# A change to a kernel

A Trainium2 kernel in Tile. Each change is traced through the code before it is run; then its result is given, and at the end why.

## The inputs

From the reference program:

~~~python
D_MODEL = 2048
BATCH = 1
SEQ = 512
DEPTH = 1
CHUNK = 64
PLE_DIM = 256
EPS = 1e-6
ATT_HEAD_DIM = 64
ATT_WIDTH = D_MODEL // 2
ATT_HEADS = ATT_WIDTH // ATT_HEAD_DIM
BAND_CHUNKS = 9
MAX_REL_DIST = 256
GLA_HEADS = 4
GLA_WIDTH = D_MODEL // 2
GLA_DV = GLA_WIDTH // GLA_HEADS
GLA_KEY_WIDTH = GLA_WIDTH // 2
GLA_DK = GLA_KEY_WIDTH // GLA_HEADS
GLA_GATE_RANK = 16
GLA_GATE_TAU = 16.0
MIX_WIDTH = ATT_WIDTH + GLA_WIDTH
IN_SPLITS = (ATT_WIDTH, ATT_WIDTH, ATT_WIDTH,
             GLA_KEY_WIDTH, GLA_KEY_WIDTH,
             GLA_WIDTH, GLA_WIDTH,
             GLA_GATE_RANK)
IN_PROJ_WIDTH = sum(IN_SPLITS)
D_FF = 5632
CONV_WIDTH = 3
kernel_name = "hybrid_chunked_attn_gla_convffn_ple"
_drawn_inputs = setup_inputs
def setup_inputs(seed: int = 0) -> dict:
    key = jax.random.key(seed)
    ks = jax.random.split(key, 20)
    f32 = jnp.float32
    def nrm(k, shape, scale):
        return jax.random.normal(k, shape, f32) * scale
    def gain(k, shape):
        return 1.0 + 0.05 * jax.random.normal(k, shape, f32)
    return {
        "x": nrm(ks[0], (BATCH, SEQ, D_MODEL), 1.0),
        "p": nrm(ks[1], (DEPTH, BATCH, SEQ, PLE_DIM), 1.0),
        "norm_mix_w": gain(ks[2], (DEPTH, D_MODEL)),
        "w_in": nrm(ks[3], (DEPTH, D_MODEL, IN_PROJ_WIDTH), D_MODEL ** -0.5),
        "att_rel_bias": nrm(ks[4], (DEPTH, ATT_HEADS, 2 * MAX_REL_DIST + 1), 0.3),
        "w_gla_gate_up": nrm(ks[5], (DEPTH, GLA_GATE_RANK, GLA_KEY_WIDTH), GLA_GATE_RANK ** -0.5),
        "b_gla_gate": nrm(ks[6], (DEPTH, GLA_KEY_WIDTH), 0.5),
        "gla_norm_w": gain(ks[7], (DEPTH, GLA_DV)),
        "w_out": nrm(ks[8], (DEPTH, MIX_WIDTH, D_MODEL), MIX_WIDTH ** -0.5),
        "norm_ffn_w": gain(ks[9], (DEPTH, D_MODEL)),
        "w_ffn_up": nrm(ks[10], (DEPTH, D_MODEL, 2 * D_FF), D_MODEL ** -0.5),
        "w_ffn_conv": nrm(ks[11], (DEPTH, CONV_WIDTH, 2 * D_FF), CONV_WIDTH ** -0.5),
        "b_ffn_conv": nrm(ks[12], (DEPTH, 2 * D_FF), 0.02),
        "w_ffn_down": nrm(ks[13], (DEPTH, D_FF, D_MODEL), D_FF ** -0.5),
        "norm_ple_w": gain(ks[14], (DEPTH, D_MODEL)),
        "w_ple_gate": nrm(ks[15], (DEPTH, D_MODEL, D_MODEL), D_MODEL ** -0.5),
        "w_ple_proj": nrm(ks[16], (DEPTH, PLE_DIM, D_MODEL), PLE_DIM ** -0.5),
        "final_norm_w": gain(ks[17], (D_MODEL,)),
    }
def setup_inputs(seed=0):
    import zlib
    import numpy as np
    out = dict(_drawn_inputs(seed))
    spreads = {}
    factors = {'gla_norm_w': 2.707, 'b_ffn_conv': 4.21, 'norm_ple_w': 21.289, 'att_rel_bias': 3.219}
    for name, (base, spread) in spreads.items():
        noise = np.random.default_rng([zlib.crc32(name.encode()), seed]).standard_normal(out[name].shape)
        drawn = base * np.exp(spread * noise) if base else spread * noise
        out[name] = __import__('jax').numpy.asarray(drawn.astype(out[name].dtype))
    for name, factor in factors.items():
        out[name] = (out[name] * factor).astype(out[name].dtype)
    return out
~~~

## The kernel

This version passes the check below. Parts that the changes do not touch are left out, as marked.

~~~python
from contextlib import ExitStack
import concourse.bass as bass
import concourse.tile as tile
from concourse import mybir
from concourse.masks import make_identity
from concourse._compat import with_exitstack
F32 = mybir.dt.float32
F32R = mybir.dt.float32r
I32 = mybir.dt.int32
AF = mybir.ActivationFunctionType
ALU = mybir.AluOpType
P = 128
T = 512
D = 2048
KD = D // P
CHUNK = 64
NCH = T // CHUNK
TT = T // P
# ... lines 19 to 38 stand in the diff
    nc.gpsimd.memset(ones, 1.0)
    epst = cp.tile([P, 1], F32, name="epst")
    nc.gpsimd.memset(epst, EPS)
    warm = cp.tile([P, 1], F32, name="warm")
    nc.scalar.activation(warm, ones[:, 0:1], AF.Copy)
    pw = pa.tile([P, T], F32, tag="aux", name="pw")
    for _ in range(11):
        nc.tensor.matmul(pw[:, :P], ones, ones, start=True, stop=True)
# ... lines 47 to 62 stand in the diff
                between()
            c = slice(i * w, (i + 1) * w)
            nc.sync.dma_start(raw[:, c], src[:, c])
            nc.scalar.activation(hi[:, c], raw[:, c], AF.Copy)
            nc.vector.tensor_tensor(lo[:, c], raw[:, c], hi[:, c].bitcast(F32), ALU.subtract)
        return hi, lo
    def mm3(po, whi, wlo, act, start, stop):
        nc.tensor.matmul(po, whi, act[:, 0, :], start=start, stop=False)
        nc.tensor.matmul(po, whi, act[:, 1, :], start=False, stop=False)
        nc.tensor.matmul(po, wlo, act[:, 0, :], start=False, stop=stop)
    def proj(po, srcs, acts, name, order=None):
        nk = len(acts)
        order = list(order or range(nk))
        per = 8
        tiles = {}
        for i, kt in enumerate(order):
            h = kt // per
            if h not in tiles:
                tiles[h] = srcs[h] if isinstance(srcs[h], tuple) else wtile(srcs[h], f"{name}_{h}")
            hi, lo = tiles[h]
            o = (kt % per) * P
            mm3(po, hi[:, o:o + P], lo[:, o:o + P], acts[kt], i == 0, i == nk - 1)
    def split(dst, src):
        nc.scalar.activation(dst[:, 0, :], src, AF.Copy)
        nc.vector.tensor_tensor(dst[:, 1, :], src, dst[:, 0, :].bitcast(F32), ALU.subtract)
    def split_scaled(dst, src, col):
        nc.scalar.activation(dst[:, 0, :], src, AF.Copy, scale=col)
        nc.vector.scalar_tensor_tensor(dst[:, 1, :], src, col, dst[:, 0, :].bitcast(F32), ALU.mult, ALU.subtract)
    def sq_acc(src, first, cl=slice(0, T)):
        if first:
            nc.scalar.activation(acc[:, cl], src, AF.Square)
        else:
            s = tp.tile([P, T], F32, tag="sq", name="sq")[:, cl]
            nc.scalar.activation(s, src, AF.Square)
            nc.vector.tensor_tensor(acc[:, cl], acc[:, cl], s, ALU.add)
    def rstd_tok(parts, n, dst):
# ... lines 99 to 111 left out
        nc.vector.scalar_tensor_tensor(dst, t, 1.5, y, ALU.add, ALU.mult)
    def rstd_bc(rt):
        nt = rt.shape[1]
        dg = tp.tile([P, T], F32, tag="dg", name="dg", bufs=1)
        for t in range(nt):
            nc.vector.tensor_scalar(dg[:, t * P:(t + 1) * P], ident, rt[:, t:t + 1], None, ALU.mult)
        pb = psum_aux("pb")[:, :nt * P]
        nc.tensor.matmul(pb, ones, dg[:, :nt * P], start=True, stop=True)
        return pb
    def rstd_wide(sumsq, n, dst):
        c = sumsq.shape[1]
        ms = psum_aux("msw")[:, :c]
        nc.tensor.matmul(ms, ones, sumsq, start=True, stop=True)
        nc.scalar.activation(dst, ms, AF.Ln, scale=1.0 / n, bias=epst)
        a = tp.tile([P, T], F32, tag="nwa", name="nwa", bufs=1)[:, :c]
        t = tp.tile([P, T], F32, tag="dg", name="nwt", bufs=1)[:, :c]
        nc.vector.tensor_scalar(a, ms, 1.0 / n, EPS, ALU.mult, ALU.add)
        nc.scalar.activation(dst, dst, AF.Exp, scale=-0.5)
        nc.vector.tensor_tensor(t, dst, dst, ALU.mult)
        nc.vector.scalar_tensor_tensor(t, t, -0.5, a, ALU.mult, ALU.mult)
# ... lines 132 to 139 stand in the diff
    gnw = cols[:, 4 * KD + 4:4 * KD + 6]
    h1 = []
    def load_input(kt):
        if kt == 0:
            nc.sync.dma_start(cols, A["cols"])
        xt = xslot(kt, f"x0_{kt}")
        nc.sync.dma_start(xt, A["x"][kt])
        h = slot(kt, f"h1_{kt}")
        split_scaled(h, xt, nmix[:, kt:kt + 1])
        h1.append(h)
        return xt
    def vproj(src, V, start=False):
        for c in range(2):
            ps = [psum_mm(f"v{c}_{t}") for t in range(TT)]
            for kp in range(KD // 2):
                first = start and c == 0
                xs = []
                if first and kp > 0:
                    xs.append(load_input(2 * kp))
                hi, lo = wtile(src[c, kp], f"wv{c}_{kp}", 2 if first and kp < 2 else 1,
# ... lines 160 to 166 left out
                for j in range(2):
                    kt = 2 * kp + j
                    wh = hi[:, j * T:(j + 1) * T]
                    wl = lo[:, j * T:(j + 1) * T]
                    for t in range(TT):
                        sl = slice(t * P, (t + 1) * P)
                        nc.tensor.matmul(ps[t], h1[kt][:, 0, sl], wh, start=kt == 0, stop=False)
                        nc.tensor.matmul(ps[t], h1[kt][:, 0, sl], wl, start=False, stop=False)
                        nc.tensor.matmul(ps[t], h1[kt][:, 1, sl], wh, start=False, stop=kt == KD - 1)
            for t in range(TT):
                nc.scalar.activation(V[:, t, c * T:(c + 1) * T], ps[t], AF.Copy, scale=rtok[:, t:t + 1])
    def first_stats():
        rstd_tok([acc], D, rtok)
        nc.scalar.activation(rb, rstd_bc(rtok), AF.Copy)
    onorm = []
    def gate_block(j):
        pr = psum_mm("pr")
        proj(pr, [A["w_blk"][24 + j, i] for i in range(2)], h1, f"wr{j}")
        r = tp.tile([P, T], F32, tag="sq", name="r")
        nc.vector.tensor_tensor(r, pr, rb, ALU.mult)
# ... lines 187 to 195 stand in the diff
            causal = gp.tile([P, P], I32, name="causal")
            nc.gpsimd.memset(causal, 1)
            nc.gpsimd.affine_select(causal, causal, pattern=[[1, P]], compare_op=ALU.is_ge, fill=0, base=0, channel_multiplier=-1)
            attn_t = []
            for i in range(2):
                t = gp.tile([P, T], F32, name=f"attnT{i}")
                nc.gpsimd.memset(t, 0.0)
                attn_t.append(t)
            V = vp.tile([P, TT, 1024], F32, tag="V", name="Vg")
# ... lines 205 to 213 stand in the diff
            nc.scalar.activation(g3[:, :, 0:16], gl3, AF.Copy)
            nc.vector.tensor_tensor(g3[:, :, 16:32], gl3, g3[:, :, 0:16].bitcast(F32), ALU.subtract)
            plr = psum_mm("plr")
            for kt in range(KD):
                w = glh[:, kt * 32:kt * 32 + P]
                nc.tensor.matmul(plr, w, h1[kt][:, 0, :], start=kt == 0, stop=False)
                nc.tensor.matmul(plr, w, h1[kt][:, 1, :], start=False, stop=kt == KD - 1)
            lr = gp.tile([P, T], F32, name="lr")[0:32]
            nc.vector.tensor_tensor(lr, plr[0:32, :], rb[0:32, :], ALU.mult)
            def gt(name, tag, bufs=1, cols=T):
                return gp.tile([P, cols], F32, tag=tag, name=name, bufs=bufs)
            def gla_proj(hd):
                pz = psum_aux("pz")
# ... lines 227 to 229 left out
                nc.scalar.activation(e, pz, AF.Abs, bias=b)
                nc.scalar.activation(e, e, AF.Exp, scale=-1.0)
                nc.scalar.activation(e, e, AF.Ln, bias=1.0)
# ... lines 233 to 238 left out
                last = cs3[:, :, CHUNK - 1:CHUNK]
# ... lines 240 to 270 left out
            def gla_core(hd, eb, en, dd, dec2):
# ... lines 272 to 290 left out
                at = attn_t[hd % 2]
# ... lines 292 to 295 left out
                for t in range(TT - 1):
                    pu = psum_aux("pu")[:, 0:256]
# ... lines 298 to 306 left out
                for vb in range(2):
                    po = psum_aux("po")
                    for t in range(TT):
                        sl = slice(t * P, (t + 1) * P)
                        c0 = hd * 256 + vb * P
# ... lines 312 to 316 left out
                    if vb == 0:
                        nc.scalar.activation(s2, ov, AF.Square)
                    else:
                        s3 = tp.tile([P, T], F32, tag="sq", name="s3")
                        nc.scalar.activation(s3, ov, AF.Square)
                        nc.vector.tensor_tensor(s2, s2, s3, ALU.add)
                    o.append(ov)
                rg = gt("rg", "rg")
                rstd_wide(s2, 256, rg)
                for vb in range(2):
                    nc.vector.scalar_tensor_tensor(o[vb], o[vb], gnw[:, vb:vb + 1], rg, ALU.mult, ALU.mult)
                    onorm.append(o[vb])
            st = gla_proj(0)
            for hd in range(1, 4):
                nxt = gla_proj(hd)
                gla_core(hd - 1, *st)
                st = nxt
            gate_block(0)
            gate_block(1)
            gla_core(3, *st)
# ... lines 337 to 343 stand in the diff
                qf = ap.tile([P, T], F32, tag="qkf", name="qf")
                nc.vector.scalar_tensor_tensor(qf, pq, 0.125, rb, ALU.mult, ALU.mult)
                Q = [ap.tile([P, T], F32R, tag=f"Q{s}", name=f"Q{s}") for s in range(2)]
                for s in range(2):
                    a, z = s * 64, 64 - s * 64
                    nc.scalar.activation(Q[s][a:a + 64], qf[a:a + 64], AF.Copy)
                    nc.vector.tensor_tensor(Q[s][z:z + 64], qf[a:a + 64], Q[s][a:a + 64].bitcast(F32), ALU.subtract)
                return Q
            def att_k(b):
                pk = psum_mm("pka")
                proj(pk, [A["w_blk"][8 + b, i] for i in range(2)], h1, f"wka{b}")
                kf = ap.tile([P, T], F32, tag="qkf", name="kf")
                nc.vector.tensor_tensor(kf, pk, rb, ALU.mult)
                Kh = [ap.tile([P, T], F32R, tag=f"Kh{s}", name=f"Kh{s}") for s in range(2)]
                Kl = [ap.tile([P, T], F32R, tag=f"Kl{s}", name=f"Kl{s}") for s in range(2)]
                for s in range(2):
                    a, z = s * 64, 64 - s * 64
                    nc.scalar.activation(Kh[s][a:a + 64], kf[a:a + 64], AF.Copy)
                    nc.scalar.activation(Kh[s][z:z + 64], kf[a:a + 64], AF.Copy)
# ... lines 363 to 388 left out
            def att_transpose(probs):
                PT = []
                for s in range(2):
                    pt = ap.tile([P, TT, T], F32, tag=f"PT{s}", name=f"PT{s}")
# ... lines 393 to 402 left out
            def att_out(b, PT):
                py = psum_aux("py")
                for kt in range(TT):
                    for s in range(2):
                        c0 = (2 * b + s) * 64
                        nc.tensor.matmul(py[s * 64:(s + 1) * 64, kt * P:T], Va[:, kt, c0:c0 + 64], PT[s][:, kt, kt * P:T],
                                         start=kt == 0, stop=kt == TT - 1)
                y = xslot(b, f"ya{b}")
                nc.vector.tensor_copy(y, py)
                ya.append(y)
            vproj(A["w_v_a"], Va)
            probs = None
            for b in range(9):
# ... lines 416 to 418 left out
                    gate_block(2)
                if b > 0:
                    PT = att_transpose(probs)
                if b < 8:
                    Kh, Kl = att_k(b)
                else:
                    gate_block(3)
                if b > 0:
# ... lines 427 to 583 stand in the diff
    return np.ascontiguousarray(w.reshape(k // 1024, 8, P, m // P, P).transpose(3, 0, 2, 1, 4).reshape(m // P, k // 1024, P, 1024))
def _vblocks(w):
    import numpy as np
    return np.ascontiguousarray(w.reshape(KD // 2, 2, P, 2, T).transpose(3, 0, 2, 1, 4).reshape(2, KD // 2, P, 1024))
def _layout(x, p, norm_mix_w, w_in, att_rel_bias, w_gla_gate_up, b_gla_gate, gla_norm_w,
            w_out, norm_ffn_w, w_ffn_up, w_ffn_conv, b_ffn_conv, w_ffn_down,
            norm_ple_w, w_ple_gate, w_ple_proj, final_norm_w):
    import numpy as np
    c = np.ascontiguousarray
    cols = lambda v: c(v.reshape(-1, P).T)
    wi = w_in[0]
    a = {
        "x": c(x[0].T).reshape(KD, P, T),
        "p": c(p[0, 0].T).reshape(2, P, T),
# ... lines 598 to 600 left out
        "w_blk": _blocks(np.concatenate([wi[:, 0:2048], wi[:, 3072:4096], wi[:, 5120:6144]], axis=1)),
        "w_v_a": _vblocks(wi[:, 2048:3072]),
        "w_v_g": _vblocks(wi[:, 4096:5120]),
        "w_gate": c(wi[:, 6144:6160].reshape(KD, P, 16).transpose(1, 0, 2).reshape(P, KD * 16)),
        "w_out": _blocks(w_out[0]),
        "w_up": _blocks(w_ffn_up[0]),
        "conv": c(np.concatenate([w_ffn_conv[0], b_ffn_conv[0][None]], axis=0).reshape(4, 2 * FB, P).transpose(2, 1, 0)),
        "w_ple_gate": _blocks(w_ple_gate[0]),
# ... lines 609 to 618 stand in the diff
def kernel(**inputs):
    import numpy as np
    import concourse.bacc as bacc
    from concourse.bass_utils import run_bass_kernel_spmd
    arrays = _layout(**{k: np.asarray(v) for k, v in inputs.items()})
    nc = bacc.Bacc("TRN2", target_bir_lowering=False, num_devices=1)
    A = {}
    for n, a in arrays.items():
        A[n] = nc.dram_tensor("in_" + n, a.shape, mybir.dt.from_np(a.dtype), kind="ExternalInput").ap()
    out = nc.dram_tensor("out_0", (KD, P, T), F32, kind="ExternalOutput").ap()
    with tile.TileContext(nc) as tc:
        encoder_block(tc, A, out)
    r = run_bass_kernel_spmd(nc, [{"in_" + n: a for n, a in arrays.items()}], core_ids=[0])
    y = r.results[0]["out_0"]
    return np.ascontiguousarray(y.reshape(D, T).T).reshape(1, T, D)
~~~

## The check

Each version is built for the chip and then run in the instruction-level simulator with its race detector on. The run must end, and the outputs must be finite and agree with the reference within bounds. A version can fail by a data race, a semaphore race, a deadlock, NaN or inf, wrong values, a read of memory that it has not written, or a refusal by the build. The simulator fills memory that was never written with NaN and refuses most reads of bytes that still belong to an earlier tile. Tile gives a tile its slot at its first write; tiles of one tag take their slots in the order in which the code first writes them, while other ready work may be reordered; a deadlock over slots is found when the kernel is built.

## Change 1, to the kernel above

~~~diff
--- before.py
+++ after.py
@@ -19,20 +19,33 @@
 EPS = 1e-6
 DFF = 5632
 FB = DFF // P
-GROUPS = (4, 8, 8, 8, 8, 8)
+CHUNKS = (16, 14, 14)
 TAU = 16.0
 NEG = -1.0e30
+OPS = ("R11", "R21", "R22", "N1", "T3", "N2", "T4")
+PRODUCTS = {"P1": ("L11", "R11", "A"), "P2": ("L12", "R21", "B"), "P6": ("S2", "N2", "A"), "P5": ("S1", "N1", "C"),
+            "P7": ("S3", "T3", "A"), "P3": ("S4", "R22", "C"), "P4": ("L22", "T4", "A")}
+PLAIN = ("P1", "P2", "P6", "P5", "P7", "P3", "P4")
+LATE_B = ("P1", "P3", "P6", "P5", "P7", "P2", "P4")
+HALVES = ("P1", "P2", "P6", "P7", "P4", "P5", "P3")
+RINGS = {"wr": ("r0", "r1", "r2"), "wh": ("h0", "h1", "h2"), "wl": ("l0", "l1", "l2"), "u": ("u0", "u1"),
+         "c": ("c0", "c1"), "x": ("x0", "x1")}
+PAIR_TAGS = ("r3", "r4", "r5", "r6", "r7", "u0", "u1", "c0")
+LATE = ("c1", "x0", "x1")
+RAW = ("L11", "L12", "S1", "S2", "S3", "S4", "L22")
 @with_exitstack
 def encoder_block(ctx: ExitStack, tc: tile.TileContext, A, out):
     nc = tc.nc
     PSUM = bass.MemoryType.PSUM
     cp = ctx.enter_context(tc.tile_pool(name="const", bufs=1))
-    hp = ctx.enter_context(tc.tile_pool(name="h", bufs=1))
-    xp = ctx.enter_context(tc.tile_pool(name="x", bufs=1))
-    wp = ctx.enter_context(tc.tile_pool(name="w", bufs=3))
     tp = ctx.enter_context(tc.tile_pool(name="tmp", bufs=2))
-    pm = ctx.enter_context(tc.tile_pool(name="pm", bufs=4, space=PSUM))
-    pa = ctx.enter_context(tc.tile_pool(name="pa", bufs=4, space=PSUM))
+    pg = ctx.enter_context(tc.tile_pool(name="pages", bufs=1))
+    dp = ctx.enter_context(tc.tile_pool(name="dram", bufs=1, space=bass.MemoryType.DRAM))
+    hctx = ExitStack()
+    hp = hctx.enter_context(tc.tile_pool(name="h", bufs=1))
+    pctx = ExitStack()
+    pm = pctx.enter_context(tc.tile_pool(name="pm", bufs=4, space=PSUM))
+    pa = pctx.enter_context(tc.tile_pool(name="pa", bufs=4, space=PSUM))
     ident = cp.tile([P, P], F32, name="ident")
     make_identity(nc, ident)
     ones = cp.tile([P, P], F32, name="ones")
@@ -47,16 +60,26 @@
     acc = cp.tile([P, T], F32, name="acc")
     rb = cp.tile([P, T], F32, name="rb")
     rtok = cp.tile([P, TT], F32, name="rtok")
+    cw = cp.tile([P, 2 * FB, 4], F32, name="cw")
+    counts = {}
+    def page(ring, name, dt=F32, shape=(P, 1024)):
+        tags = RINGS[ring]
+        i = counts.get(ring, 0)
+        counts[ring] = i + 1
+        tag = tags[i % len(tags)]
+        return page_pool(tag).tile(list(shape), dt, tag=tag, name=name)
+    late = []
+    def page_pool(tag):
+        return late[0] if tag in LATE else pg
+    aux = [lambda name: pa.tile([P, T], F32, tag="aux", name=name)]
     def psum_mm(name):
         return pm.tile([P, T], F32, tag="mm", name=name)
     def psum_aux(name):
-        return pa.tile([P, T], F32, tag="aux", name=name)
-    def wtile(src, name, parts=1, between=None, dst=None):
+        return aux[0](name)
+    def wtile(src, name, parts=1, between=None):
         n = src.shape[1]
-        raw = wp.tile([P, 1024], F32, tag="wr", name=name + "_r")
-        if dst is None:
-            dst = [wp.tile([P, 1024], F32R, tag=t, name=name + t) for t in ("wh", "wl")]
-        hi, lo = dst
+        raw = page("wr", name + "_r")
+        hi, lo = page("wh", name + "_h", F32R), page("wl", name + "_l", F32R)
         w = n // parts
         for i in range(parts):
             if i and between is not None:
@@ -132,8 +155,9 @@
         nc.vector.scalar_tensor_tensor(dst, t, 1.5, dst, ALU.add, ALU.mult)
     def slot(i, name, dt=F32R):
         return hp.tile([P, 2, T], dt, tag=f"h{i}", name=name)
+    pairs = [pg.tile([P, 2, T], F32, tag=t, name=f"pair_{t}") for t in PAIR_TAGS]
     def xslot(i, name):
-        return xp.tile([P, T], F32, tag=f"x{i}", name=name)
+        return pairs[i % 8][:, i // 8, :]
     cols = cp.tile([P, 4 * KD + 6], F32, name="cols")
     nmix, nffn, nple, nfin = (cols[:, i * KD:(i + 1) * KD] for i in range(4))
     bgate = cols[:, 4 * KD:4 * KD + 4]
@@ -187,9 +211,9 @@
         nc.scalar.activation(r, r, AF.Silu)
         nc.vector.tensor_tensor(onorm[j], onorm[j], r, ALU.mult)
     with ExitStack() as mix:
-        vp = mix.enter_context(tc.tile_pool(name="v", bufs=1))
+        vp = mix.enter_context(tc.tile_pool(name="v", bufs=1, side="right"))
         with ExitStack() as gctx:
-            gp = gctx.enter_context(tc.tile_pool(name="gla", bufs=1))
+            gp = gctx.enter_context(tc.tile_pool(name="gla", bufs=1, side="right"))
             reset = gp.tile([P, T], F32, name="reset")
             nc.gpsimd.memset(reset, 1.0)
             nc.gpsimd.memset(reset.rearrange("p (c j) -> p c j", j=CHUNK)[:, :, 0:1], 0.0)
@@ -205,9 +229,9 @@
             vproj(A["w_v_g"], V, True)
             up2 = gp.tile([P, T], F32, name="up2")[0:32]
             nc.sync.dma_start(up2, A["gate_up"])
-            gl = wp.tile([P, 1024], F32, tag="wr", name="wgate_r")
+            gl = page("wr", "wgate_r")
             nc.sync.dma_start(gl[:, :256], A["w_gate"])
-            glh = wp.tile([P, 1024], F32R, tag="wh", name="glh")
+            glh = page("wh", "glh", F32R)
             nc.scalar.activation(glh[:, KD * 32:KD * 32 + 96], attn_t[0][:, 0:96], AF.Copy)
             gl3 = gl[:, :256].rearrange("p (k r) -> p k r", r=16)
             g3 = glh[:, :KD * 32].rearrange("p (k r) -> p k r", r=32)
@@ -337,7 +361,7 @@
         Va = vp.tile([P, TT, 1024], F32, tag="V", name="Va")
         ya = []
         with ExitStack() as actx:
-            ap = actx.enter_context(tc.tile_pool(name="att", bufs=1))
+            ap = actx.enter_context(tc.tile_pool(name="att", bufs=1, side="right"))
             def att_q(b):
                 pq = psum_mm("pqa")
                 proj(pq, [A["w_blk"][b, i] for i in range(2)], h1, f"wqa{b}")
@@ -427,157 +451,392 @@
                     att_out(b - 1, PT)
                 if b < 8:
                     probs = att_probs(b, Q, Kh, Kl)
-    fp = ctx.enter_context(tc.tile_pool(name="ffn", bufs=1))
-    def gslot(j, name, dt=F32R):
-        return fp.tile([P, 2, T], dt, tag=f"g{j}", name=name)
-    ymix = []
-    for b in range(8):
-        g = gslot(b, f"ya_s{b}")
-        split(g, ya[b])
-        ymix.append(g)
+    late.append(ctx.enter_context(tc.tile_pool(name="late", bufs=1, side="right", reuse_waits="tile")))
+    xa = ctx.enter_context(tc.tile_pool(name="xa", bufs=1, side="right", reuse_waits="tile"))
+    def scratch(name, shape):
+        return dp.tile(list(shape), F32, name=name)
+    def operand_scratch(name, kb):
+        n = (min(4, kb), kb - 4)
+        return {(op, g): dp.tile([P, n[g] * 256], F32, name=f"{name}_{op}{g}") for op in OPS for g in range(2)}
+    def store_operand(xd, op, k, src):
+        c = k % 4 * 256
+        nc.sync.dma_start(xd[op, k // 4][:, c:c + 256], src)
+    def store_pair(xd, k, a, b, parts=None):
+        t = page("x", "tp").rearrange("p (o t) -> p o t", o=4)
+        a0, a1, b0, b1 = a[:, 0:256], a[:, 256:512], b[:, 0:256], b[:, 256:512]
+        store_operand(xd, "R11", k, a0)
+        store_operand(xd, "R21", k, b0)
+        store_operand(xd, "R22", k, b1)
+        nc.vector.tensor_tensor(t[:, 0, :], a0, a1, ALU.subtract)
+        store_operand(xd, "N1", k, t[:, 0, :])
+        nc.vector.tensor_tensor(t[:, 1, :], b1, a1, ALU.subtract)
+        store_operand(xd, "T3", k, t[:, 1, :])
+        nc.vector.scalar_tensor_tensor(t[:, 2, :], t[:, 0, :], -1.0, b1, ALU.mult, ALU.subtract)
+        store_operand(xd, "N2", k, t[:, 2, :])
+        nc.vector.scalar_tensor_tensor(t[:, 3, :], t[:, 2, :], -1.0, b0, ALU.mult, ALU.subtract)
+        store_operand(xd, "T4", k, t[:, 3, :])
+    mixd = operand_scratch("mix", 8)
+    def mix_pair(b):
+        store_pair(mixd, b, pairs[b][:, 0, :], pairs[b][:, 1, :])
+    for b in range(4):
+        mix_pair(b)
     for j in range(4, 8):
         gate_block(j)
-    for j in range(8):
-        h = slot(j, f"yg_s{j}")
-        split(h, onorm[j])
-        ymix.append(h)
-    xr = []
-    for kt in range(KD):
-        t = xslot(kt, f"x1_{kt}")
-        nc.sync.dma_start(t, A["x"][kt])
-        xr.append(t)
-    h2 = []
-    for m in range(KD):
-        po = psum_mm("pout")
-        order = None if m < KD - 1 else list(range(8, 16)) + list(range(8))
-        proj(po, [A["w_out"][m, i] for i in range(2)], ymix, f"wo{m}", order)
-        nc.vector.tensor_tensor(xr[m], po, xr[m], ALU.add)
-        h = slot((m + 8) % KD, f"h2_{m}")
-        split_scaled(h, xr[m], nffn[:, m:m + 1])
-        sq_acc(xr[m], m == 0)
-        h2.append(h)
-    cw = fp.tile([P, 2 * FB, 4], F32, name="cw")
+        mix_pair(j)
+    hctx.close()
+    xb = ctx.enter_context(tc.tile_pool(name="xb", bufs=1, reuse_waits="tile"))
+    X_TAGS = [(op, g) for op in ("R11", "R21", "N2", "N1", "T3", "R22", "T4") for g in range(2)]
+    def xtile(op, g, name, dt=F32R):
+        pool = xa if X_TAGS.index((op, g)) < 6 else xb
+        return pool.tile([P, 2, 1024], dt, tag=f"{op}{g}", name=name)
     nc.sync.dma_start(cw, A["conv"])
-    upad = []
-    for s in range(2):
-        for i in range(2):
-            u = fp.tile([P, T + 2], F32, name=f"u{s}{i}")
-            nc.vector.memset(u[:, 0:2], 0.0)
-            upad.append(u)
-    h3 = [None] * KD
-    f0 = 0
-    for gi, ng in enumerate(GROUPS):
-        g = []
-        for j in range(ng):
-            f = f0 + j
-            conv = []
+    pt = xtile("R22", 1, "pT", F32)[:, 0, :].rearrange("p (k t) -> p k t", k=2)
+    nc.sync.dma_start(pt, A["p"].rearrange("k p t -> p k t"))
+    ps_ = xtile("T4", 1, "ps").rearrange("p h (k t) -> p k h t", k=2)
+    for k in range(2):
+        split(ps_[:, k], pt[:, k, :])
+    ppd = scratch("ppd", (8, 2, P, T))
+    for m4 in range(4):
+        hi, lo = wtile(A["w_ple_proj"][m4], f"wpp{m4}")
+        for i in range(0, 4, 2):
+            o = xtile(("R22", "T4")[i // 2], 0, "pp", F32)[:, 0, :].rearrange("p (s t) -> p s t", s=2)
             for s in range(2):
-                blk = s * FB + f
-                pu = psum_mm("pup")
-                proj(pu, [A["w_up"][blk, i] for i in range(2)], h2, f"wu{blk}")
-                if f == 0 and s == 0:
-                    rstd_wide(acc, D, rb)
-                u = upad[2 * s + f % 2]
-                nc.vector.tensor_tensor(u[:, 2:], pu, rb, ALU.mult)
-                c = fp.tile([P, T], F32, tag=f"c{s}", name=f"c{s}", bufs=2)
-                nc.scalar.activation(c, u[:, 2:], AF.Identity, scale=cw[:, blk, 2:3], bias=cw[:, blk, 3:4])
-                nc.vector.scalar_tensor_tensor(c, u[:, 1:T + 1], cw[:, blk, 1:2], c, ALU.mult, ALU.add)
-                nc.vector.scalar_tensor_tensor(c, u[:, 0:T], cw[:, blk, 0:1], c, ALU.mult, ALU.add)
-                conv.append(c)
-            nc.scalar.activation(conv[0], conv[0], AF.Gelu_apprx_tanh)
-            nc.vector.tensor_tensor(conv[1], conv[0], conv[1], ALU.mult)
-            gs = gslot(j, f"g{gi}_{j}")
-            split(gs, conv[1])
-            g.append(gs)
-        last = gi == len(GROUPS) - 1
-        for m in range(KD):
-            po = psum_mm("pdn")
-            proj(po, [A[f"w_dn{gi}"][m]], g, f"wd{gi}_{m}")
-            nc.vector.tensor_tensor(xr[m], po, xr[m], ALU.add)
-            if last:
-                h = slot(m, f"h3_{m}")
-                split_scaled(h, xr[m], nple[:, m:m + 1])
-                sq_acc(xr[m], m == 0)
-                h3[m] = h
-        f0 += ng
-    ps_ = []
-    for k in range(2):
-        t = fp.tile([P, T], F32, tag="r", name="pT", bufs=2)
-        nc.sync.dma_start(t, A["p"][k])
-        s = gslot(k, f"pT{k}")
-        split(s, t)
-        ps_.append(s)
-    def ple_mm(m, cl, proj_w, gate_w):
-        n = cl.stop - cl.start
-        pp = psum_aux("pp")[:, :n]
-        for k in range(2):
-            c0 = ((m % 4) * 2 + k) * P
-            mm3(pp, proj_w[0][:, c0:c0 + P], proj_w[1][:, c0:c0 + P], ps_[k][:, :, cl], k == 0, k == 1)
-        pg = psum_mm("pg")[:, :n]
-        proj(pg, gate_w, [h[:, :, cl] for h in h3], f"wpg{m}")
-        return pp, pg
-    def ple_add(m, cl, pp, pg):
-        n = cl.stop - cl.start
-        s = fp.tile([P, T], F32, tag="c0", name="sg", bufs=2)[:, :n]
-        nc.vector.tensor_tensor(s, pg, rb[:, cl], ALU.mult)
-        nc.scalar.activation(s, s, AF.Sigmoid)
-        nc.vector.tensor_tensor(s, pp, s, ALU.mult)
-        nc.vector.tensor_tensor(xr[m][:, cl], xr[m][:, cl], s, ALU.add)
-    def gate_src(m):
-        return [A["w_ple_gate"][m, i] for i in range(2)]
-    full = slice(0, T)
-    lo_half, hi_half = slice(0, T // 2), slice(T // 2, T)
-    for m in range(KD - 2):
-        if m % 4 == 0:
-            dst = None
-            if m == KD - 4:
-                dst = [gslot(6 + i, f"wpp_{i}").rearrange("p a t -> p (a t)") for i in range(2)]
-            pw_ = wtile(A["w_ple_proj"][m // 4], f"wpp{m}", dst=dst)
-        pp, pg = ple_mm(m, full, pw_, gate_src(m))
-        if m == 0:
+                m = 4 * m4 + i + s
+                pp = psum_mm("pp")
+                for k in range(2):
+                    c0 = ((i + s) * 2 + k) * P
+                    mm3(pp, hi[:, c0:c0 + P], lo[:, c0:c0 + P], ps_[:, k], k == 0, k == 1)
+                nc.scalar.activation(o[:, s, :], pp, AF.Copy)
+                nc.sync.dma_start(ppd[m % 8, m // 8], o[:, s, :])
+    pctx.close()
+    pp_ = ctx.enter_context(tc.tile_pool(name="banks", bufs=1, space=PSUM, reuse_waits="tile"))
+    nbank = [0]
+    def aux_bank(name):
+        nbank[0] += 1
+        return pp_.tile([P, T], F32, tag=f"b{6 + nbank[0] % 2}", name=name)
+    aux[0] = aux_bank
+    class Stage:
+        def __init__(self, name, units, kb, xd, weights, after, first=PLAIN, last=PLAIN, begin=None):
+            self.name, self.kb, self.xd, self.weights, self.after = name, kb, xd, weights, after
+            self.begin = begin or (lambda u: None)
+            self.n = (4, kb - 4)
+            self.x = {}
+            self.units = [Unit(self, u, first if i == 0 else last if i == len(units) - 1 else PLAIN)
+                          for i, u in enumerate(units)]
+            self.units[-1].last = True
+            self.units[0].first = True
+        def prepare(self, op, g):
+            w = self.n[g] * 256
+            t = xtile(op, g, f"{self.name}_{op}{g}")
+            self.x[op, g] = t
+            raw = t[:, 1, :w]
+            nc.sync.dma_start(raw.bitcast(F32), self.xd[op, g])
+            nc.scalar.activation(t[:, 0, :w], raw.bitcast(F32), AF.Copy)
+            nc.vector.tensor_tensor(raw, raw.bitcast(F32), t[:, 0, :w].bitcast(F32), ALU.subtract)
+    class Unit:
+        def __init__(self, stage, u, order):
+            self.stage, self.u, self.order = stage, u, order
+            self.first = self.last = False
+            self.w = {}
+            self.uses = dict(L11=2, L12=2, S1=2, S2=2, S3=1, S4=1, L22=1)
+            self.seen = set()
+            self.banks = {}
+    def base(unit):
+        return 7 * unit.index
+    def raw_page(unit, name):
+        s = base(unit) + RAW.index(name)
+        t = pg.tile([P, 1024], F32, tag=f"r{s % 8}", name=name.lower())
+        unit.w[name] = t
+        return t
+    def load(s):
+        i, j = divmod(s, 7)
+        if i >= len(units):
+            return
+        unit, name = units[i], RAW[j]
+        n = unit.stage.kb * P
+        src = lambda q: unit.stage.weights(unit.u, q)
+        if name in ("L11", "L12", "L22"):
+            nc.sync.dma_start(raw_page(unit, name)[:, :n], src(name))
+        elif name in ("S1", "S3"):
+            t = raw_page(unit, name)[:, :n]
+            nc.sync.dma_start(t, src("L21"))
+            nc.gpsimd.dma_start(t, src("L22" if name == "S1" else "L11"), accum_op=ALU.add)
+    def used(unit, name):
+        unit.uses[name] -= 1
+        if unit.uses[name] == 0:
+            load(base(unit) + RAW.index(name) + 8)
+    def ensure(unit, name):
+        if name not in ("S2", "S4") or name in unit.w:
+            return
+        p, q = {"S2": ("S1", "L11"), "S4": ("S2", "L12")}[name]
+        ensure(unit, p)
+        n = unit.stage.kb * P
+        t = raw_page(unit, name)
+        nc.vector.tensor_tensor(t[:, :n], unit.w[p][:, :n], unit.w[q][:, :n], ALU.add)
+        used(unit, p)
+        used(unit, q)
+    def prep(i):
+        if i >= len(steps):
+            return
+        unit, prod = steps[i]
+        name = PRODUCTS[prod][0]
+        n = unit.stage.kb * P
+        ensure(unit, name)
+        raw = unit.w[name]
+        hi, lo = page("wh", "wh", F32R), page("wl", "wl", F32R)
+        nc.scalar.activation(hi[:, :n], raw[:, :n], AF.Copy)
+        nc.vector.tensor_tensor(lo[:, :n], raw[:, :n], hi[:, :n].bitcast(F32), ALU.subtract)
+        unit.w[prod] = hi, lo
+        used(unit, name)
+        if i + 1 < len(steps):
+            nxt, np_ = steps[i + 1]
+            ensure(nxt, PRODUCTS[np_][0])
+    def bank(unit, name):
+        if name not in unit.banks:
+            if name == "D":
+                unit.banks[name] = aux_bank("accD")
+            else:
+                tag = "ABC".index(name) + 3 * (unit.index % 2)
+                unit.banks[name] = pp_.tile([P, T], F32, tag=f"b{tag}", name="acc" + name)
+            return unit.banks[name], True
+        return unit.banks[name], False
+    def product(unit, prod):
+        _, op, b = PRODUCTS[prod]
+        if prod == "P3" and "P5" not in unit.seen:
+            b = "D"
+        unit.seen.add(prod)
+        t, fresh = bank(unit, b)
+        t = t[:, 0:256]
+        hi, lo = unit.w[prod]
+        st = unit.stage
+        kb = st.kb
+        for k in range(kb):
+            x = st.x[op, k // 4]
+            c = slice(k % 4 * 256, k % 4 * 256 + 256)
+            w = slice(k * P, k * P + P)
+            end = k == kb - 1
+            kw = {} if fresh else {"skip_group_check": True}
+            nc.tensor.matmul(t, hi[:, w], x[:, 0, c], start=fresh and k == 0, stop=False, **kw)
+            nc.tensor.matmul(t, hi[:, w], x[:, 1, c], start=False, stop=False, **kw)
+            nc.tensor.matmul(t, lo[:, w], x[:, 0, c], start=False, stop=end, **kw)
+        if not hasattr(unit, "o"):
+            unit.o = page("u", "u").rearrange("p (s t) -> p s t", s=2)
+            unit.have = set()
+        q = {"P1": [("C11", 1)], "P2": [("C11", 1)], "P6": [("C12", 1)], "P5": [("C22", -1)],
+             "P7": [("C22", -1)], "P3": [("C12", 1)], "P4": [("C21", -1)]}[prod]
+        if prod == "P5" and "P3" in unit.seen:
+            q = q + [("C12", 1)]
+        for quarter, sign in q:
+            s, h = int(quarter[1]) - 1, int(quarter[2]) - 1
+            dst = unit.o[:, s, 256 * h:256 * h + 256]
+            if quarter not in unit.have:
+                unit.have.add(quarter)
+                nc.scalar.activation(dst, t, AF.Copy, scale=float(sign))
+            else:
+                nc.vector.tensor_tensor(dst, dst, t, ALU.add if sign > 0 else ALU.subtract)
+    x_in = A["x"].rearrange("(s m) p t -> m p s t", s=2)
+    streams = [x_in] + [scratch(f"x{i}d", (8, P, 2, T)) for i in range(1, 4)]
+    h2d, h3d = operand_scratch("h2", 8), operand_scratch("h3", 8)
+    gd = [operand_scratch(f"g{i}", n // 2) for i, n in enumerate(CHUNKS)]
+    x3d = scratch("x3d", (8, P, 2, T))
+    def load_x(src, unit):
+        unit.xs = page("c", "xs").rearrange("p (s t) -> p s t", s=2)
+        nc.sync.dma_start(unit.xs, src[unit.u])
+    def squares(t, first):
+        for s in range(2):
+            sq_acc(t[:, s, :], first and s == 0)
+    def residual(dst, unit):
+        nc.vector.tensor_tensor(unit.xs, unit.o, unit.xs, ALU.add)
+        nc.sync.dma_start(dst[unit.u], unit.xs)
+    def normed(xd, col, unit):
+        m = unit.u
+        for s in range(2):
+            nc.scalar.activation(unit.o[:, s, :], unit.xs[:, s, :], AF.Copy, scale=col[:, m + 8 * s:m + 8 * s + 1])
+        store_pair(xd, m, unit.o[:, 0, :], unit.o[:, 1, :])
+    def residual_quarters(dst, xd, col, unit):
+        m = unit.u
+        t = page("x", "tp").rearrange("p (o t) -> p o t", o=4)
+        for s, h, op in ((0, 0, "R11"), (1, 1, "R22"), (0, 1, None), (1, 0, "R21")):
+            c = slice(256 * h, 256 * h + 256)
+            nc.vector.tensor_tensor(unit.xs[:, s, c], unit.o[:, s, c], unit.xs[:, s, c], ALU.add)
+            nc.scalar.activation(unit.o[:, s, c], unit.xs[:, s, c], AF.Copy, scale=col[:, m + 8 * s:m + 8 * s + 1])
+            if op:
+                store_operand(xd, op, m, unit.o[:, s, c])
+            a0, a1, b0, b1 = (unit.o[:, i // 2, 256 * (i % 2):256 * (i % 2) + 256] for i in range(4))
+            if (s, h) == (0, 1):
+                nc.vector.tensor_tensor(t[:, 0, :], a0, a1, ALU.subtract)
+                store_operand(xd, "N1", m, t[:, 0, :])
+                nc.vector.scalar_tensor_tensor(t[:, 2, :], t[:, 0, :], -1.0, b1, ALU.mult, ALU.subtract)
+                store_operand(xd, "N2", m, t[:, 2, :])
+                nc.vector.tensor_tensor(t[:, 1, :], b1, a1, ALU.subtract)
+                store_operand(xd, "T3", m, t[:, 1, :])
+            if (s, h) == (1, 0):
+                nc.vector.scalar_tensor_tensor(t[:, 3, :], t[:, 2, :], -1.0, b0, ALU.mult, ALU.subtract)
+                store_operand(xd, "T4", m, t[:, 3, :])
+        nc.sync.dma_start(dst[m], unit.xs)
+    def after_norm(src_dst, xd, col):
+        def after(unit):
+            first = unit.first
+            if unit.last:
+                return [lambda: residual_quarters(src_dst, xd, col, unit), lambda: squares(unit.xs, first)], True
+            return [lambda: residual(src_dst, unit), lambda: squares(unit.xs, first),
+                    lambda: normed(xd, col, unit)], False
+        return after
+    def after_add(dst):
+        def after(unit):
+            return [lambda: residual(dst, unit)], False
+        return after
+    rb2 = rb[:, None, :].broadcast_to([P, 2, T])
+    held = {}
+    def after_up(unit):
+        f, c = unit.u, None
+        tasks = []
+        def scale():
+            if unit.first:
+                rstd_wide(acc, D, rb)
+            nc.vector.tensor_tensor(unit.o, unit.o, rb2, ALU.mult)
+            unit.c = page("c", "cv").rearrange("p (s t) -> p s t", s=2)
+        def tap(s, j):
+            blk = s * FB + f
+            u, c = unit.o[:, s, :], unit.c[:, s, :]
+            if j == 2:
+                nc.scalar.activation(c, u, AF.Identity, scale=cw[:, blk, 2:3], bias=cw[:, blk, 3:4])
+            else:
+                d = 2 - j
+                nc.vector.scalar_tensor_tensor(c[:, d:], u[:, :T - d], cw[:, blk, j:j + 1], c[:, d:], ALU.mult, ALU.add)
+        def gate():
+            nc.scalar.activation(unit.c[:, 0, :], unit.c[:, 0, :], AF.Gelu_apprx_tanh)
+            g = unit.c[:, 1, :]
+            nc.vector.tensor_tensor(g, unit.c[:, 0, :], g, ALU.mult)
+            ci, k, second = unit.slot
+            if not second:
+                held[0] = g
+            else:
+                store_pair(gd[ci], k, held[0], g)
+        tasks.append(scale)
+        for s in range(2):
+            tasks.append(lambda s=s: [tap(s, 2), tap(s, 1), tap(s, 0)])
+        tasks.append(gate)
+        return tasks, False
+    def begin_gate(unit):
+        load_x(streams[3], unit)
+        unit.pp = page("x", "ppl").rearrange("p (s t) -> p s t", s=2)
+        nc.sync.dma_start(unit.pp, ppd[unit.u].rearrange("s p t -> p s t"))
+    def gated(unit, c=slice(0, T)):
+        o, w = unit.o[:, :, c], c.stop - c.start
+        if unit.first:
             rstd_wide(acc, D, rb)
-        ple_add(m, full, pp, pg)
-        sq_acc(xr[m], m == 0)
-    kept = []
-    for m in (KD - 2, KD - 1):
-        tiles = []
-        for i in range(2):
-            dst = None
-            if m == KD - 2:
-                dst = [gslot(2 + 2 * i + j, f"wpg_{i}{j}").rearrange("p a t -> p (a t)") for j in range(2)]
-            tiles.append(wtile(A["w_ple_gate"][m, i], f"wpg{m}_{i}", dst=dst))
-        kept.append(tiles)
-        ple_add(m, lo_half, *ple_mm(m, lo_half, pw_, tiles))
-        sq_acc(xr[m][:, lo_half], False, lo_half)
-    def rms_tokens(parts, name):
+        nc.vector.tensor_tensor(o, o, rb[:, None, c].broadcast_to([P, 2, w]), ALU.mult)
+        nc.scalar.activation(o, o, AF.Sigmoid)
+        nc.vector.tensor_tensor(o, o, unit.pp[:, :, c], ALU.mult)
+        nc.vector.tensor_tensor(unit.xs[:, :, c], unit.xs[:, :, c], o, ALU.add)
+        for s in range(2):
+            sq_acc(unit.xs[:, s, c], unit.first and s == 0, c)
+    def after_gate(unit):
+        def finished():
+            gated(unit)
+            nc.sync.dma_start(x3d[unit.u], unit.xs)
+        return [finished], False
+    blk2 = lambda w: lambda m, q: w[m + 8 * (q[1] == "2"), int(q[2]) - 1]
+    stages = [Stage("wo", list(range(8)), 8, mixd, blk2(A["w_out"]), after_norm(streams[1], h2d, nffn),
+                    begin=lambda u: load_x(streams[0], u))]
+    order, f0, slots = [], 0, {}
+    for ci, n in enumerate(CHUNKS):
+        for k in range(n // 2):
+            for second in range(2):
+                f = f0 + k + second * n // 2
+                order.append(f)
+                slots[f] = (ci, k, second)
+        f0 += n
+    stages.append(Stage("up", order, 8, h2d, lambda f, q: A["w_up"][f + FB * (q[1] == "2"), int(q[2]) - 1], after_up,
+                        first=LATE_B))
+    for u in stages[1].units:
+        u.slot = slots[u.u]
+    mids = streams[1:3] + [scratch("x2d_", (8, P, 2, T)), streams[3]]
+    for ci, n in enumerate(CHUNKS):
+        stages.append(Stage(f"dn{ci}", list(range(8)), n // 2, gd[ci], blk2(A[f"w_dn{ci}"]),
+                            after_add(mids[ci + 1]) if ci < 2 else after_norm(streams[3], h3d, nple),
+                            begin=lambda u, s=mids[ci]: load_x(s, u)))
+    stages.append(Stage("pg", list(range(8)), 8, h3d, blk2(A["w_ple_gate"]), after_gate, first=LATE_B, last=HALVES,
+                        begin=begin_gate))
+    units = [u for st in stages for u in st.units]
+    steps = []
+    for i, u in enumerate(units):
+        u.index = i
+        steps += [(u, p) for p in u.order]
+    for s in range(8):
+        load(s)
+    for op in [PRODUCTS[p][1] for p in stages[0].units[0].order]:
+        for g in range(2):
+            stages[0].prepare(op, g)
+    prep(0)
+    prep(1)
+    pending = []
+    x3 = {}
+    def rms_tokens(parts):
         rt = tp.tile([P, TT], F32, tag="rt", name="rt")[:, :2]
         rstd_tok(parts, D, rt)
-        pb = rstd_bc(rt)
-        rf = fp.tile([P, T], F32, tag="r", name=name, bufs=2)[:, :T // 2]
-        nc.scalar.activation(rf, pb, AF.Copy)
-        return pb, rf
-    def finish(cl, pb, rf, slots):
-        for m4 in range(4):
-            o = slots(m4)
-            for i in range(4):
-                m = 4 * m4 + i
-                if i == 3:
-                    nc.gpsimd.tensor_scalar(xr[m][:, cl], xr[m][:, cl], nfin[:, m:m + 1], None, ALU.mult)
-                    nc.gpsimd.tensor_tensor(o[:, i, :], xr[m][:, cl], rf, ALU.mult)
-                else:
-                    nc.vector.scalar_tensor_tensor(o[:, i, :], xr[m][:, cl], nfin[:, m:m + 1], pb, ALU.mult, ALU.mult)
-                if i % 2 == 1:
-                    nc.sync.dma_start(out[m - 1:m + 1, :, cl].rearrange("m p t -> p m t"), o[:, i - 1:i + 1, :])
-    pb0, rf0 = rms_tokens([acc[:, lo_half]], "rf0")
-    ple_add(KD - 2, hi_half, *ple_mm(KD - 2, hi_half, pw_, kept[0]))
-    sq_acc(xr[KD - 2][:, hi_half], False, hi_half)
-    ple_add(KD - 1, hi_half, *ple_mm(KD - 1, hi_half, pw_, kept[1]))
-    sq = tp.tile([P, T], F32, tag="sq", name="sq")[:, hi_half]
-    nc.scalar.activation(sq, xr[KD - 1][:, hi_half], AF.Square)
-    pb1, rf1 = rms_tokens([acc[:, hi_half], sq], "rf1")
-    finish(lo_half, rf0, rf0,
-           lambda m4: wp.tile([P, 1024], F32, tag="wr", name=f"out{m4}").rearrange("p (b t) -> p b t", t=T // 2))
-    finish(hi_half, pb1, rf1, lambda m4: gslot(2 + m4, f"fin{m4}", F32).rearrange("p a (b t) -> p (a b) t", t=T // 2))
+        return rstd_bc(rt)
+    def reload(i):
+        t = xtile(("R11", "R21")[i // 2], i % 2, "x3", F32)
+        for j in range(2):
+            m = 2 * i + j
+            if m < 7:
+                x3[m] = t[:, j, :].rearrange("p (s t) -> p s t", s=2)
+                nc.sync.dma_start(x3[m], x3d[m])
+    out2 = out.rearrange("(s m) p t -> m p s t", s=2)
+    def finish(c, pb):
+        for m in range(8):
+            t = x3[m]
+            for s in range(2):
+                b = m + 8 * s
+                nc.vector.scalar_tensor_tensor(t[:, s, c], t[:, s, c], nfin[:, b:b + 1], pb, ALU.mult, ALU.mult)
+            nc.sync.dma_start(out2[m][:, :, c], t[:, :, c])
+    for i, (unit, prod) in enumerate(steps):
+        j = i % 7
+        st = unit.stage
+        if j == 0:
+            st.begin(unit)
+        prep(i + 2)
+        final = unit is units[-1]
+        si = stages.index(st)
+        if (unit.last or unit.first) and si + unit.last < len(stages):
+            nxt = stages[si + 1] if unit.last else st
+            if (unit.last and si + 1 < len(stages)) or (unit.first and si > 0):
+                at = j if unit.last else 7 + j
+                done = {PRODUCTS[p][1]: n for n, p in enumerate(stages[stages.index(nxt) - 1].units[-1].order)}
+                for n, p in enumerate(nxt.units[0].order):
+                    op = PRODUCTS[p][1]
+                    for g in range(2):
+                        when = max(done[op] + 1, 2 * n + 1 if n < 3 else n + 4)
+                        if when == at and (op, g) not in nxt.x:
+                            nxt.prepare(op, g)
+        product(unit, prod)
+        if pending:
+            left = 7 - j
+            for _ in range(-(-len(pending) // left)):
+                pending.pop(0)()
+        if final and prod in ("P1", "P2"):
+            for n in range(2):
+                reload(2 * (prod == "P2") + n)
+        if final and prod == "P4":
+            lo_half = slice(0, 256)
+            gated(unit, lo_half)
+            x3[unit.u] = unit.xs
+            pb0 = rms_tokens([acc[:, lo_half]])
+        if j == 6 and not final:
+            tasks, now = st.after(unit)
+            assert not pending
+            if now:
+                for t in tasks:
+                    t()
+            else:
+                pending = list(tasks)
+    hi_half = slice(256, T)
+    gated(unit, hi_half)
+    pb1 = rms_tokens([acc[:, hi_half]])
+    finish(lo_half, pb0)
+    finish(hi_half, pb1)
 def _blocks(w):
     import numpy as np
     k, m = w.shape
@@ -609,10 +868,10 @@
         "w_ple_proj": c(w_ple_proj[0].reshape(2, P, 4, 4, P).transpose(2, 1, 3, 0, 4).reshape(4, P, 1024)),
     }
     f0 = 0
-    for gi, ng in enumerate(GROUPS):
-        wd = w_ffn_down[0][f0 * P:(f0 + ng) * P]
-        a[f"w_dn{gi}"] = c(wd.reshape(ng, P, KD, P).transpose(2, 1, 0, 3).reshape(KD, P, ng * P))
-        f0 += ng
+    for ci, n in enumerate(CHUNKS):
+        wd = w_ffn_down[0][f0 * P:(f0 + n) * P]
+        a[f"w_dn{ci}"] = c(wd.reshape(2, n // 2, P, KD, P).transpose(3, 0, 2, 1, 4).reshape(KD, 2, P, n // 2 * P))
+        f0 += n
     pos = np.arange(P)[:, None] + (T - P) - np.arange(T)[None, :]
     a["bias"] = c(att_rel_bias[0][:, np.clip(pos, -256, 256) + 256])
     return a
~~~

### Trace

1. Hunks in order.
 - Constants: `CHUNKS`, seven products, rings; `PAIR_TAGS` r3..r7, u0, u1, c0.
 - Pools: `pages`, a DRAM pool, `h` and the PSUM pools in their own stacks; `cw` becomes const.
 - `page(ring)`: picks `tags[i % len(tags)]` from a call count per ring. `wtile` uses rings wr/wh/wl.
 - `xslot`: views of eight `pairs` tiles.
 - v, gla, att pools: `side="right"`. wgate pages come from the rings.
 - Tail: right pools `late` (c1, x0, x1) and `xa`; `store_pair` to DRAM; `xb` after `hctx.close()`; PSUM `banks` b0..b7; stages wo, up, dn0..2, pg with seven products per unit; a `pending` task list; a final half-split.
 - `_layout`: `w_dn` in three chunks, split into K halves.

2. Is the algebra right? `N1`=R11-R12, `T3`=R22-R12, `N2`=-(R11-R12)-R22, `T4`=-N2-R21. Weights give S1=L21+L22, S2=S1+L11, S3=L21+L11, S4=S2+L12. With the first output row negated this is Winograd's scheme. Bank A after P1, P6 holds -U2, and `"P6": [("C12", 1)]` with C=P5+P3 gives C12. `"P7"` and `"P5"` with sign -1 give C22, and P4 with -1 gives C21. In LATE_B, P3 comes before P5 and goes to bank D, then P5 adds `("C12", 1)`. HALVES has both low quarters, C11 and C21, after P4. The values agree.

3. Does a matmul with `start=False` land on set bits? A bank tile is fresh on its first product, with `start=fresh and k == 0`; its later products use the same 256 columns. The Trainium skill's PSUM page says a write without `first_mm` adds where the bit is set and overwrites where it is clear, and these bits were set by the first product. Groups A, B, C sit in different banks, so no start clears another group. This closes.

4. Space near the tail, with h still open. Const: 512+512+32+32+2048+2048+32+1408+288 = 6912. Pages: 17 tags x 4096 = 69632. h: 16 x 4096 = 65536. tmp: sq 4096, dg 2048, nwa 2048, rt 64, plus unseen small tiles of `rstd_tok`. Right: late 12288, xa 6 x 8192 = 49152. The sum is 211776 plus those small tiles, against about 208 KiB. It fits by about 1 KB if the unseen tiles are [P, TT] columns. xb takes 8 x 8192 = 65536, just what h gave back. Early, only `cw` (1408) is added over the old pools; the unprinted gla and att tiles keep that total from being formed.

5. Raw ring, tag `r{s % 8}`, s = 7*unit + index. Unit 0 takes s=0..6 and unit 1's L11 takes s=7. L11 of unit 0 has two uses (P1, S2); after S2 is formed, `load(base + 0 + 8)` loads s=8, unit 1's L12, into r0. S2 of unit 1 is s=10, following s=2, S1 of unit 0, whose uses (P5, S2) are past. S4 at s=12 follows S3 at s=4, used by P7 before. For a LATE_B first unit, S4 is formed at the `prep` of its P1; the previous unit's S3 and L12 are exhausted by then. No new page precedes an old page's last use here.

6. Rings wh/wl have three pages and `prep(i + 2)` runs before `product(i)`: pages i, i+1, i+2 are live, which is three. Ring u: `unit.o` of unit i is used by pending tasks during unit i+1; two tags suffice, since pending empties by j=6 (`left = 7 - j`, four tasks at most).

7. Ring c, two tags. In wo, unit 0's `load_x` takes one tag, and unit 1's `st.begin` takes the other while unit 0's pending tasks read `unit.xs`. At unit 2 unit 0 is finished. The last wo unit has `now` True, so nothing is pending at the switch to up. Good.

8. Ring c inside up. `begin` is empty; `scale` does `unit.c = page("c", "cv")` once per unit. Units come in pairs: the first sets `held[0] = g`, a view of its cv; the second calls `store_pair(gd[ci], k, held[0], g)`. Middle pair 20, 21: cv20 on one tag, cv21 on the other, stored, then cv22 reuses cv20's tag. This works while `scale` of the second unit is the very next call on the ring.

9. Is it still the next call at the switch from up to dn0? There are 44 up units, so the last pair is 42, 43. During unit 43's products pending runs unit 42's tasks: cv42 gets tag c_a, and `held[0]` points into it. At j=6 of unit 43, `after_up` returns `tasks, False`, so `pending` holds scale, two taps, gate for unit 43, none run. The next step is dn0 unit 0, j=0: `if j == 0: st.begin(unit)` runs first and calls `load_x`, where `unit.xs = page("c", "xs")` takes c_b. That tag held cv41, already stored, so the load is fine.

10. Then `product(unit, prod)`, then `pending.pop(0)()` runs unit 43's `scale`: `page("c", "cv")` is the next count, `i % 2`, hence c_a again. That is the tag of cv42, still held. The first write of cv43 is `nc.scalar.activation(c, u, AF.Identity, ...)` in tap(s, 2). With one buffer per tag it needs cv42 released, and the release needs every accessor of cv42.

11. Can cv42's remaining readers run first by reordering? They are in `store_pair(gd[2], 6, held[0], g)`. The stores of a0 and `t[:, 0, :]` need only cv42. But `nc.vector.tensor_tensor(t[:, 1, :], b1, a1, ALU.subtract)` reads a1 from cv42 and b1 from cv43, where b1 comes from gate's multiply on cv43. So cv43's first write waits for the release of cv42, that release waits for this subtract, and the subtract waits for cv43. The cycle is closed by data, and no schedule breaks it.

12. Does the parity or a third tag save it? `RINGS["c"]` is `("c0", "c1")`, and strict alternation puts counts n and n+2 on one tag whatever n is. Both pools have `bufs=1`. The finding stands.

13. Remaining places. dn0 to dn1 and dn1 to dn2: pending is only `residual`, which allocates no c page. dn2 to pg: `now` is True. At the end, `pb1` may take `pb0`'s bank tag (rstd_tok's bank count is unprinted), yet `finish(lo_half, pb0)` does not depend on pb1, so it can go first. In the final gate after P4, only low quarters are read, all complete.

14. Weighing: the arithmetic, raw ring and PSUM use hold; space is tight but appears to fit. The certain fault is the c ring at up to dn0: cv43 needs the slot of cv42, whose last reader needs cv43. The forecast is a deadlock over slots, found when the kernel is built; a refusal for space is the lesser possibility.

Verdict before the run: it deadlocks (chance of passing: 7 in 100).

### Result

The version deadlocked.

~~~text
DeadlockException: Deadlock detected!
Tile cv_18017 (needed by I-18056, InstActivation from kernel.py::703) is waiting for a slot of tag 'c0' of pool 'pages' (bufs=1); all of that tag's slots are held by cv_17750.
Tile dn1_R110_19655 (needed by I-19656, InstDMACopy from kernel.py::533) is waiting for a slot of tag 'R110' of pool 'xa' (bufs=1); all of that tag's slots are held by dn0_R110_17755.
Tile dn1_R111_19659 (needed by I-19660, InstDMACopy from kernel.py::533) is waiting for a slot of tag 'R111' of pool 'xa' (bufs=1); all of that tag's slots are held by dn0_R111_17759.
Tile dn1_R210_19732 (needed by I-19733, InstDMACopy from kernel.py::533) is waiting for a slot of tag 'R210' of pool 'xa' (bufs=1); all of that tag's slots are held by dn0_R210_17838.
Tile dn1_R211_19736 (needed by I-19737, InstDMACopy from kernel.py::533) is waiting for a slot of tag 'R211' of pool 'xa' (bufs=1); all of that tag's slots are held by dn0_R211_17842.
Tile dn1_N20_19801 (needed by I-19802, InstDMACopy from kernel.py::533) is waiting for a slot of tag 'N20' of pool 'xa' (bufs=1); all of that tag's slots are held by dn0_N20_17909.
Tile dn1_N21_19805 (needed by I-19806, InstDMACopy from kernel.py::533) is waiting for a slot of tag 'N21' of pool 'xa' (bufs=1); all of that tag's slots are held by dn0_N21_17913.
Tile dn1_N10_19873 (needed by I-19874, InstDMACopy from kernel.py::533) is waiting for a slot of tag 'N10' of pool 'xb' (bufs=1); all of that tag's slots are held by dn0_N10_17981.
Tile dn1_N11_19877 (needed by I-19878, InstDMACopy from kernel.py::533) is waiting for a slot of tag 'N11' of pool 'xb' (bufs=1); all of that tag's slots are held by dn0_N11_17985.
Tile dn1_T30_19911 (needed by I-19912, InstDMACopy from kernel.py::533) is waiting for a slot of tag 'T30' of pool 'xb' (bufs=1); all of that tag's slots are held by dn0_T30_18022.
[cut]
~~~

## Trying a fix

Trace steps 9 to 11 found it: `cv_18017` is cv43, `cv_17750` is cv42, on 'c0'; the printed dn1 waits may merely follow, and the list is cut. `begin` must follow `scale`. Separately, `prepare` at at=1, 5 or 6 reads `h2d`, `h3d` group 1 before its last stores.

~~~diff
--- before.py
+++ after.py
@@ -796,6 +796,4 @@
         j = i % 7
         st = unit.stage
-        if j == 0:
-            st.begin(unit)
         prep(i + 2)
         final = unit is units[-1]
@@ -809,5 +807,5 @@
                     op = PRODUCTS[p][1]
                     for g in range(2):
-                        when = max(done[op] + 1, 2 * n + 1 if n < 3 else n + 4)
+                        when = max(done[op] + 1, 2 * n + 1 if n < 3 else n + 4, 7 * g)
                         if when == at and (op, g) not in nxt.x:
                             nxt.prepare(op, g)
@@ -817,4 +815,6 @@
             for _ in range(-(-len(pending) // left)):
                 pending.pop(0)()
+        if j == 0:
+            st.begin(unit)
         if final and prod in ("P1", "P2"):
             for n in range(2):
~~~

cv43 now takes c1 from the stored cv41; dn0's first `xs` takes c0 and waits for cv42, whose readers need no `xs`. With `7 * g`, group 1 is read after `residual_quarters` and still before P1 of the next stage, so no unwritten DRAM is read. No tile is added, so space is unchanged. The left-out lines and the final half-split, which the deadlock kept from running, remain the risk. Chance of passing: 72 in 100.

The patched version passed the check.

The pass confirms that moving `begin` cures the slot cycle; the patched version was not run on a chip. No run tested `7 * g` alone, so the early group 1 read rests on the code. It also moves group 1 reads of dn0 to dn2 later, whose `gd` stores need no such wait, and every unit whose `begin` issues a load now issues it after its first product; the units of up have an empty `begin`. The forecast's "still before P1 of the next stage" is false for T3, R21 and T4: their group 1 is prepared at 8, 9 and 10 for `LATE_B`.

## Why change 1 failed

The rule comes from the code and the message: a tag with one buffer cannot be reused while a reader of the old tile depends on the new one. Before the change, the conv tiles had `bufs=2` for each of `c0` and `c1`, `split(gs, conv[1])` consumed each result within its own block, and no conv tile was held for a later block or shared its tag with a residual load.

On a chip. The build stops while the instructions are being ordered, so no program exists and nothing reaches a chip.

The trace in hindsight. The forecast was right. Steps 9 to 11 decided it, and step 11 closed the cycle through a1 and b1. Recounted: 16 + 14 + 14 gives 44 units, the last pair is 42 and 43 with `gd[2]` and k = 6, and the step 4 total is 211776 bytes. Step 4 rested on unseen small tiles; the patched version leaves the pools alone and builds, which settles the space doubt. Step 13 left open the banks of `pb0` and `pb1`; the patched version does not touch those lines and passes, so they do not deadlock. The trace did not examine when `prepare` reads the DRAM operands: for up and pg, group 1 of R11, N2 and R22 was read at 1, 5 and 6 of the previous stage's last unit, while k = 7 is stored only after that unit's last product. The build stopped before any run could show it.

To carry over. When a small ring of single-buffer tags serves deferred tasks as well as a new stage's loads, count the ring calls in emission order across each stage switch, and check whether a tile held for a later pair gets its tag claimed by its own partner. At the same switch, check that each early read of a scratch tensor comes after its last store in the code.
